# A change to a kernel

A Trainium2 kernel in raw Bass. Each change is traced through the code before it is run; then its result is given, and at the end why.

## The inputs

From the reference program:

~~~python
D_MODEL = 1024
BATCH = 1
SEQ = 256
DEPTH = 2
D_FF = 2816
FFN_RESID = 0.5
EPS = 1e-6
GM_WIDTH = 512
GM_GROUPS = 4
GM_GROUP_DIM = GM_WIDTH // GM_GROUPS
GM_CHUNK = 128
MLA_HEADS = 8
MLA_Q_RANK = 384
MLA_KV_RANK = 256
MLA_NOPE = 64
MLA_ROPE = 32
MLA_QK_DIM = MLA_NOPE + MLA_ROPE
MLA_V = 64
MLA_WIDTH = MLA_HEADS * MLA_V
ROPE_THETA = 10000.0
Q_BLOCK = 128
SSD_HEADS = 8
SSD_HEAD_DIM = 64
SSD_INNER = SSD_HEADS * SSD_HEAD_DIM
SSD_GROUPS = 2
SSD_STATE = 128
SSD_CONV = 4
SSD_CHUNK = 128
SSD_CONV_DIM = SSD_INNER + 2 * SSD_GROUPS * SSD_STATE
N_BRANCH = 3
BRANCH_WIDTH = 512
IN_WIDTHS = (2 * GM_WIDTH, MLA_Q_RANK, MLA_KV_RANK, MLA_ROPE, SSD_INNER, SSD_CONV_DIM, SSD_HEADS, N_BRANCH * D_MODEL)
IN_COLS = sum(IN_WIDTHS)
IN_OFFSETS = tuple(int(v) for v in np.cumsum(IN_WIDTHS)[:-1])
GRID_W = 64
CTX_LEN = 256
N_MIXERS = 4
MIX_RET, MIX_NAT, MIX_POOL, MIX_SWA = 0, 1, 2, 3
N_RET = len(range(MIX_RET, DEPTH, N_MIXERS))
NEG_INF = -1e30
ROPE_BASE = 10000.0
def setup_inputs(seed=0):
    out = dict(first_inputs(seed))
    for name, value in second_inputs(seed + 1).items():
        if name != "x":
            out[name + "_2"] = value
    return out
def setup_inputs(seed=0):
    import zlib
    import numpy as np
    out = dict(_drawn_inputs(seed))
    spreads = {}
    factors = {'gm_v_norm': 7.884,
     'mla_q_norm': 8.0,
     'mla_kv_norm': 6.185,
     'mla_q_gain': 8.0,
     'mla_k_gain': 8.0,
     'ssd_conv_b': 3.112,
     'b_mod_2': 6.347,
     'norm_g_2': 8.0,
     'ret_gn_g_2': 8.0,
     'nat_rpb_2': 64.0,
     'final_norm_g_2': 8.63}
    for name, (base, spread) in spreads.items():
        noise = np.random.default_rng([zlib.crc32(name.encode()), seed]).standard_normal(out[name].shape)
        drawn = base * np.exp(spread * noise) if base else spread * noise
        out[name] = jnp.asarray(drawn.astype(out[name].dtype))
    for name, factor in factors.items():
        out[name] = (out[name] * factor).astype(out[name].dtype)
    return out
~~~

## The kernel

This version passes the check below. Parts that the changes do not touch are left out, as marked.

~~~python
from contextlib import ExitStack
import concourse.bass as bass
from concourse import mybir
F32 = mybir.dt.float32
F32R = mybir.dt.float32r
I32 = mybir.dt.int32
ALU = mybir.AluOpType
ACT = mybir.ActivationFunctionType
AX = mybir.AxisListType.X
P = 128
D = 1024
KD = D // P
# ... lines 13 to 27 left out
RINGS = {"all": ALL, "short": SHORT, "long": LONG, "turned": TURNED, "values": VALUES, "pairs": PAIRS, "downs": DOWNS,
         "turns": TURNS, "mods": MODS, "params": PARAMS}
NRAW = 3
NSPLIT = 4
SLAB = 2048
PART = SLAB // 2
GATES_OF = {("g1", 0): 0, ("g1", 1): 1}
BEHIND_DOWN = {("mx", 0), ("mx", 1), ("f1", 1), ("f2", 0), ("f2", 1), ("g2", 0), ("g1", 0), ("r",), ("g1", 1), ("n",), ("last",)}
# ... lines 36 to 42 stand in the diff
def last_tile(name):
    return 3 if NEXT_T[name] == 512 else 1
def scaled_by(name, t):
    if name in (("f1", 0), ("last",)) or t != last_tile(name):
        return (("dve", 0, 512), ("act", 512, 512))
    return (("dve", 0, 256), ("dve", 256, 256), ("dve", 512, 256), ("act", 768, 256))
def scaled_part(name, t, k):
    return [c <= k * P < c + n for _, c, n in scaled_by(name, t)].index(True)
def tile_order(name, T):
    return (2, 3, 0, 1) if name == ("g1", 0) else tuple(range(T // P))
PARTS = 9
MOD_PARTS = {("f1", 0): (0, 1), ("f2", 0): (2, 3), ("f1", 1): (4, 5), ("f2", 1): (6, 7),
             ("g1", 0): (8, 9, 10), ("g2", 0): (11, 12, 13), ("g1", 1): (14, 15, 16, 17)}
# ... lines 56 to 62 left out
C_IDENT, C_U, C_CAUSAL, C_ONES, C_NAT, C_FREQ, C_FLIP, C_END = (
# ... lines 64 to 68 left out
KINDS = {
    "pe": {"projected": "xbc dtp zp uvp cqp ckvp gp bp qp kvp wop rqp rkp rvp rgp rwp nqp nkp nvp nwp",
           "turned": "turn ty xst bt wst qkt cols modtp", "scores": "sc rap", "probs_turned": "ptp nptp", "neighbour_scores": "nsp",
           "attended": "op nop rop", "scan_sums": "csb csp cbp spp", "scan_out": "yd stp yo"},
    "act": {"projection_kept": "xr z uv cq ckv xs btok q kv rqc rkc rv rg Y0 nq nk nv gate_rows",
            "columns_hi": "xv xh yh qkT pT rah", "gate_row": "grow", "parameters": "sincos lge alog scc_half scc", "mod_rows": "modrow",
            "lows_kept": "glow ulow", "probs": "pr npr", "probs_kept": "npT", "attended_hi": "yna", "scan": "cv dte expE expc st wexp", "squares": "ssa xn qkq"},
    "dve": {"parameters": "cols_copied angles lgx lg ctx_ready modc", "columns_hi": "xhv", "columns_lo": "xT yT ral rvl", "attended_lo": "yn",
# ... lines 77 to 79 left out
            "residual": "X X3 sgg nt Y Yg", "mean_square": "ms", "gate_cols": "gcol", "norm_cols": "aff wT", "sums_kept": "gsum usum"},
    "pool": {"rstd": "rstd", "three_heads": "Yg X3", "padding": "xr0", "keys_rope": "kpe", "bias": "nbias"},
# ... lines 82 to 84 left out
class Ledger:
    def __init__(self, nc, ctx, known):
        self.nc, self.ctx, self.known = nc, ctx, known
        self.events, self.count, self.sems = {}, {}, {}
        self.bank_of, self.freed, self.params = {}, {}, 16
# ... lines 90 to 101 left out
    def all_params(self):
        return self.known.params if self.known else 16
# ... lines 104 to 108 left out
    def inc(self, stage, *key, also=(), frees=None):
        name = f"{self.name}_{KIND.get((self.name, stage), stage)}"
        n = self.l.count[name] = self.l.count.get(name, 0) + 1
        for event in ((stage, *key), *also):
            self.l.events[event] = (name, n)
        if frees is not None:
            self.l.freed[frees] = (name, n)
        return self.l.sem(name), 1
    def at(self, *event):
        return self.l.value(event)
# ... lines 119 to 121 left out
    def add(self, key, src, kt, n, by_columns=False):
# ... lines 123 to 132 left out
class Modulation:
    def __init__(self, slabs, w):
        self.halves, self.loads, self.steps, self.sums, self.rows, self.turns, self.columns = [], {}, {}, {}, {}, {}, {}
        for name, parts in MOD_PARTS.items():
            first, base = slabs.index[name, "gate", 0], len(self.halves)
            point = [mod_point(name, len(parts), i) for i in range(KD * len(parts))]
            for i, at in enumerate(point):
                c, k = parts[i // KD], i % KD
                q = base + i // 2
                if k % 2 == 0:
                    l, part = divmod(c, PARTS)
                    src = w["w_mod_2"][l][P * k:P * k + 2 * P, D * part:D * part + D]
# ... lines 145 to 154 left out
    def rows(m, k0, kt, c0, n):
        return m[k0 * P:(k0 + kt) * P, c0:c0 + n].rearrange("(k p) n -> p k n", p=P)
# ... lines 157 to 207 left out
        for i, part in enumerate("qk"):
            s.add(("r" + part, h), rows(m, 0, KD, 1024 * i + 256 * h, 256), KD, 256, by_columns=True)
        for i, part in enumerate("vg"):
# ... lines 211 to 217 left out
    for i, part in enumerate("qk"):
# ... lines 219 to 227 left out
def build(nc, w, consts, out, known):
    slabs = plan(w)
    mods = Modulation(slabs, w)
    with ExitStack() as ctx:
# ... lines 232 to 246 left out
        X = place("X", [P, 4, D])
        cols = place("cols", [P, 4, P])
# ... lines 249 to 272 left out
        rowt = arena("rowt", [P, 4, P], 24 * KB)
# ... lines 274 to 331 left out
        Y = arena("Y", [P, 4, D], 54 * KB)
        rt = arena("rt", [P, 2, 512], 70 * KB)
        gbm = arena("gbm", [P, 2, D], 30 * KB)
# ... lines 335 to 347 left out
        ident = cst[:, C_IDENT:C_IDENT + P]
        upper = cst[:, C_U:C_U + P]
        ones = cst[:, C_ONES:C_ONES + P]
        banks = ctx.enter_context(nc.psum_tensor("bank", [P, BANKS, 512], F32))
        bank = [banks[:, i, :] for i in range(BANKS)]
# ... lines 353 to 355 left out
        def unit(*key):
            return bank[L.known.bank_of[key]] if L.known else bank[0]
# ... lines 358 to 363 left out
        def col(table, row, n=1):
# ... lines 365 to 385 left out
        ROWS = (114, 104, 88, 72)
# ... lines 387 to 389 left out
        def stripe(t, n, l):
            return t[:, l, n * 512:(n + 1) * 512]
        def mirrored(a):
            return a.rearrange("p (a c) -> p a c", c=64)[:, :, ::-1]
        def view(tile, key):
            _, _, kt, n, _ = slabs.items[slabs.index[key]]
            return tile[:, 0:kt * n].rearrange("p (k n) -> p k n", n=n)
        def part_views(key, part):
            i = slabs.part_index[key, part]
            _, _, k0, kt, c0, n = slabs.parts[i]
            src = view(raw[slabs.index[key] % NRAW], key)[:, k0:k0 + kt, c0:c0 + n]
            hi, lo = (t[i % NSPLIT][:, 0:kt * n].rearrange("p (k n) -> p k n", n=n) for t in (whi, wlo))
            return src, hi, lo
# ... lines 403 to 412 left out
        def _(sp):
            e = Signals(L, "sp")
            def slab_range(a, b):
                for s in range(a, b):
                    key, src, _, _, _ = slabs.items[s]
                    if s >= NRAW:
                        old, _, _, _, parts = slabs.items[s - NRAW]
                        sp.wait_ge(*e.at("hi", old, parts - 1))
# ... lines 421 to 433 left out
            for t in range(2):
                sp.dma_start(X[:, t, :], w["x"][0, t * P:(t + 1) * P, :]).then_inc(L.sem(f"x{t}_landed"), 16)
# ... lines 436 to 438 left out
            dst, src = next(row_loads())
            sp.dma_start(dst, src).then_inc(L.sem("gains_landed"), 16)
# ... lines 441 to 443 left out
            sp.dma_start(X[:, 2:4, :], w["ctx_2"][0].rearrange("(t p) n -> p t n", p=P)).then_inc(L.sem("ctx_landed"), 16)
# ... lines 445 to 453 left out
        def _(pe):
            e = Signals(L, "pe")
            def new(*key, ring="all"):
                u = RINGS[ring][L.units[ring] % len(RINGS[ring])]
                L.units[ring] += 1
                L.bank_of[key] = u
                if u in L.held:
                    pe.wait_ge(*L.reader_of(L.held[u]))
                L.held[u] = key
                return bank[u]
# ... lines 464 to 486 left out
            def split_ready(key, part):
                pe.wait_ge(*e.at("hi", key, part))
                pe.wait_ge(*e.at("lo", key, part))
                return part_views(key, part)[1:]
            def feature_major_arriving(key, T, units, xh, xl, norm, ring):
                w = {0: split_ready(key, 0)}
                held = [new(*u, ring=ring) for u in units]
                for k in range(KD):
                    pe.wait_ge(*e.at("xT", norm, k))
                    for mc in range(2):
# ... lines 497 to 503 left out
                        if k == KD - 1:
                            also = [("used", key, mc)]
                            if len(units) == 2 or mc == 1:
                                m.then_inc(*e.inc(*units[mc % len(units)], also=also))
                            else:
                                m.then_inc(*e.inc(*also[0]))
# ... lines 510 to 515 left out
            def feature_pairs(key, u, norm=None):
                w, ps = {}, {}
                def begun(mc):
                    pe.wait_ge(*e.at("hi", key, mc))
                    w[mc] = part_views(key, mc)[1:]
                    ps[mc] = new(*u, mc, ring="pairs")
                if norm:
                    order = [(0, 0), (0, 1), (1, 0), (1, 1)] + [(mc, k) for k in range(2, KD) for mc in range(2)]
# ... lines 524 to 529 left out
                for mc in range(2):
# ... lines 531 to 539 left out
                    else:
                        m.then_inc(*e.inc(*u, also=[("used", key, mc)]))
            def feature_major(key, T, units, xh, xl, norm=None, ring="all"):
# ... lines 543 to 546 left out
                for mc in range(2):
# ... lines 548 to 554 left out
                    if T == 512 or mc == 1:
                        m.then_inc(*e.inc(*units[u], also=[("used", key, mc)]))
# ... lines 557 to 559 left out
            def rows_by(key, name, ps, xh, xl, k0, total, parts=None, hidden=None, norm=None, ring="all"):
                tiles = sorted(ps)
                for part in parts or range(slabs.items[slabs.index[key]][4]):
# ... lines 563 to 567 left out
                    for t in tiles:
# ... lines 569 to 575 left out
                        if last:
                            m.then_inc(*e.inc(*name, t, also=[("used", key, part)] if t == tiles[-1] else []))
# ... lines 578 to 581 left out
            def rows_by_tile(keys, name, ps, xh, xl, k0, total, ring="all", ahead_of_tile=lambda t: None):
                tiles = sorted(ps)
                for t in tiles:
# ... lines 585 to 588 left out
                    for key in keys:
                        for part in range(slabs.items[slabs.index[key]][4]):
# ... lines 591 to 599 left out
                            if k == total:
                                m.then_inc(*e.inc(*name, t, also=used))
# ... lines 602 to 611 left out
            def turn_in(name, T):
                order, ps = tile_order(name, T), []
                if name == ("g1", 0):
                    groups = order[:2], order[2:3], order[3:]
                else:
                    groups = (order[:-1], order[-1:]) if name in BEHIND_DOWN else (order,)
                for tiles in groups:
                    for half in range(2):
                        ks = range(4 * half, 4 * half + 4)
                        if len(ps) < KD:
                            ps += [new("turn", name, k, ring="turns" if T == 256 or name == ("g1", 0) else "all") for k in ks]
                        for t in tiles:
                            if half == 0 and t in (order[0], order[-1]):
                                o = order[-1] * P
                                for _ in range(KEEP_BUSY[name][0 if t == order[0] else 1]):
                                    pe.transpose(ps[0][:, o:o + P], ident, ident)
                            for k in ks:
                                pe.wait_ge(*e.at("xn", name, t, scaled_part(name, t, k)))
                                for _ in range(1 + (KEEP_BUSY[name][2] if t == order[-1] and k == KD - 1 else 0)):
                                    m = pe.transpose(ps[k][:, t * P:(t + 1) * P], xn[:, t, k * P:(k + 1) * P], ident)
                                if t == order[-1]:
                                    m.then_inc(*e.inc("turn", name, k))
            def turn_y(name, src, chunks, T, ready, ring="all"):
                per = 512 // T
                for u in range((chunks + per - 1) // per):
                    ps = new("ty", name, u, ring=ring)
                    for j in range(per):
# ... lines 639 to 641 left out
                        for t in tiles_of(T):
                            pe.wait_ge(*e.at(*ready, t))
                            m = pe.transpose(ps[:, j * T + t * P:j * T + (t + 1) * P],
                                             src[:, t, c * P:(c + 1) * P], ident)
                    m.then_inc(*e.inc("ty", name, u))
            def gate_row(l):
                pe.wait_ge(*e.at("gcol", l))
                ps = new("growp", l)
                m = pe.transpose(ps[0:48, 0:P], gcol, ident)
                m.then_inc(*e.inc("growp", l))
            def ffn(name, T):
                turn_in(name, T)
                L.units["pairs"] = 0
                if name == ("g1", 0):
                    L.units["all"] = 0
                for g in range(GROUPS):
                    for half, part in enumerate(("gate", "up")):
                        if g == 9 and half == 1 and name in GATES_OF:
                            gate_row(GATES_OF[name])
                        first = name if g + half == 0 else None
                        if T == 256:
                            feature_pairs((name, part, g), (part, name, g), first)
                        else:
                            feature_major((name, part, g), T, [(part, name, g, i) for i in range(2)], *xT[T], norm=first)
                        if name == ("f1", 0) and g + half == 0:
# ... lines 667 to 670 left out
                ring = "downs" if T == 256 else "all"
                for n in range(2):
                    ps = dict.fromkeys(tiles_of(T))
                    k0 = 0
                    for d in range(6 if n == 0 else 4):
                        k0 = rows_by((name, "down", n, d), ("down", name, n), ps, *hv, k0, KF,
# ... lines 677 to 695 stand in the diff
                nm = ("mx", l)
                def project(name, units, norm=None, ring="all"):
                    token_major([((name, l), 0), ((name, l), 1)], units, range(2), *xT[256], norm=norm, ring=ring)
                def gate_banks(br, n):
                    return {t: new("gp", l, br, n, t, ring="long" if br else "all") for t in range(2)}
                def gate_part(br, n, ps, part):
# ... lines 702 to 709 left out
                def scan_sums(c):
                    pe.wait_ge(*e.at("daU", l, c))
                    for h2 in range(2):
                        ps = new("csb", l, c, h2, ring="values" if c else "all")
                        m = pe.matmul(ps[:, :], ones, E_[:, 4 * h2:4 * h2 + 4, :], start=True, stop=True)
                        m.then_inc(*e.inc("csb", l, c, h2))
                    ps = new("csp", l, c, ring="turned" if c else "all")
# ... lines 717 to 719 left out
                    ps = new("cbp", l, c, ring="turned" if c else "all")
# ... lines 721 to 724 left out
                def scan_inside(c):
                    pe.wait_ge(*e.at("MT", l, c))
                    ps = new("yd", l, c, ring="short" if c else "all")
# ... lines 728 to 731 left out
                def head_turned(h):
# ... lines 733 to 735 left out
                    ps = new("qkt", l, h, ring="short")
                    for i in range(2):
                        for t in range(2):
                            m = pe.transpose(ps[0:QK, 256 * i + t * P:256 * i + (t + 1) * P],
                                             qk[:, t, 8 * i + h, :], ident)
                    m.then_inc(*e.inc("qkt", l, h))
                def attention(i):
                    if -1 <= i < HEADS - 1:
                        head_turned(i + 1)
                    if 0 <= i < HEADS:
                        h = i
                        pe.wait_ge(*e.at("qkT", l, h))
                        ps, a = new("sc", l, h, ring="short"), qkT[h % 3]
# ... lines 749 to 751 left out
                    if 1 <= i <= HEADS:
                        h = i - 1
                        pe.wait_ge(*e.at("pr", l, h))
                        ps = new("ptp", l, h, ring="short")
                        for j in range(3):
                            m = pe.transpose(ps[:, j * P:(j + 1) * P], pr[:, h % 2, j * P:(j + 1) * P], ident)
# ... lines 758 to 783 left out
                for k in range(2):
                    wh, wl = split_ready(("kv", l), k)
                    for n, t in ps:
                        m = mm3(ps[n, t][:, :], ckTh[:, k, t * P:(t + 1) * P], ckTl[:, k, t * P:(t + 1) * P],
                                wh[:, 0, n * 512:(n + 1) * 512], wl[:, 0, n * 512:(n + 1) * 512], k == 0, k == 1)
                        if k == 1:
                            also = [("used", ("kv", l), 1)] if n + t == 2 else []
                            m.then_inc(*e.inc("kvp", l, n, t, also=also))
# ... lines 792 to 974 left out
            def pair_attended(p):
# ... lines 976 to 980 left out
                ps = new("nop", p, ring="values")
# ... lines 982 to 990 left out
            for i in range(2, 20):
# ... lines 992 to 995 left out
                if i == 17:
                    pe.wait_ge(*e.at("yn", 3))
                    nw[0] = {t: new("nwp", 0, t, ring="short") for t in range(2)}
                    rows_by((("nw", 0), 0), ("nwp", 0), nw[0], *xT[256], 0, 8)
                if i == 18:
                    nw[1] = {t: new("nwp", 1, t, ring="short") for t in range(2)}
# ... lines 1002 to 1008 left out
            ffn(("g2", 1), 256)
        FIRST = {(f, l): ((f, l), "gate", 0) for f in ("f1", "f2", "g1", "g2") for l in range(DEPTH)}
# ... lines 1011 to 1013 left out
        def first_slab(until, name):
            if name in FIRST:
                until(slabs.part_index[FIRST[name], 1])
# ... lines 1017 to 1028 left out
                ahead(until, (name, "down", n, d))
        @block.scalar
        def _(act):
            e = Signals(L, "act")
            split = [0]
            def until(s):
                while split[0] <= min(s, len(slabs.parts) - 1):
# ... lines 1036 to 1042 stand in the diff
                    if i >= NSPLIT:
                        act.wait_ge(*e.at("used", *slabs.parts[i - NSPLIT][0:2]))
                    nc.scalar.activation(hi, src, ACT.Copy).then_inc(*e.inc("hi", key, part))
            A = nc.scalar.activation
            squared = []
            def squares(name, t, n):
                act.wait_ge(*e.at("X", name, t, n))
                if squared:
                    act.wait_ge(*e.at(*squared[-1]))
                squared.append(("ssa", name, t, n))
                A(junk_a[:, :], stripe(X, n, t), ACT.Square, scale=D ** -0.5,
                  accum_out=small[:, 4 * n + t:4 * n + t + 1]).then_inc(*e.inc("ssa", name, t, n))
            def first_squares(name, T):
                for t in range(T // P):
                    if squared_on_act(name, t):
                        squares(name, t, 0)
            def norm(name, T):
                def scaled(t):
                    act.wait_ge(*e.at("rstd", name, t))
                    if name == ("last",):
                        act.wait_ge(*e.at("by_gain", t))
                        A(fo[:, t, OUT[1]], fo[:, t, OUT[1]], ACT.Copy, scale=small[:, 8 + t:9 + t])\
                            .then_inc(*e.inc("out_row", t, 1))
                        return
                    for i, (engine, c, n) in enumerate(scaled_by(name, t)):
                        if engine == "act":
                            A(xn[:, t, c:c + n], X[:, t, c:c + n], ACT.Copy, scale=small[:, 8 + t:9 + t])\
# ... lines 1070 to 1081 stand in the diff
                if name == ("f1", 0):
                    squares(name, 1, 1)
                    for t in order:
                        scaled(t)
                    return
                for t in order:
                    if name == ("g1", 0) and t == 2:
                        act.wait_ge(*e.at("used", (("f2", 1), "down", 1, 3), 1))
                    if scales and name in BEHIND_DOWN:
                        scaled(scales.pop())
                    if t % 2 and (name, t) != (("g1", 0), 3):
                        squares(name, t, 1)
                    if scales:
                        scaled(scales.pop())
                    scales.append(t)
                first_slab(until, name)
                scaled(scales.pop())
            def turned(name, T, gain, bias):
                xTh = xT[T][0]
                act.wait_ge(*e.at("aff", name))
                if not bias:
                    for k in range(KD):
# ... lines 1104 to 1111 stand in the diff
                    for who in range(T // 256):
                        m = A(xn[:, 2 * who:2 * who + 2, k * P:(k + 1) * P],
                              unit("turn", name, k)[:, 256 * who:256 * who + 256].rearrange("p (t c) -> p t c", c=P),
                              ACT.Identity, scale=gain(k, who), bias=bias(k, who))
                    m.then_inc(*e.inc("xv", name, k, frees=("turn", name, k)))
            def turned_y(name, chunks, T, dst, gain=None):
                per = 512 // T
# ... lines 1119 to 1129 left out
            def mod_rows(name, at):
                if (name, at) in mods.rows:
# ... lines 1132 to 1134 left out
                    if name == ("g2", 0):
# ... lines 1136 to 1146 left out
            def short_hidden(name):
# ... lines 1148 to 1150 left out
                for g in range(GROUPS):
# ... lines 1152 to 1157 left out
                    if name == ("f1", 0):
# ... lines 1159 to 1166 left out
            def ffn(name, T, nxt):
                if T == 256:
                    short_hidden(name)
                for g in range(GROUPS if T == 512 else 0):
                    for i in range(2):
# ... lines 1172 to 1174 left out
                        if (g * (T // 256) + i) >= 2:
                            g2, i2 = divmod(g * (T // 256) + i - 2, T // 256)
                            act.wait_ge(*e.at("hidden", name, g2, i2))
# ... lines 1178 to 1202 left out
            def parameters(g):
                if g == 0:
                    act.wait_ge(*e.at("cols_copied", 2))
                    A(scc[:, :, 0], cols[:, 2, CC:CC + 8], ACT.Silu).then_inc(*e.inc("scc_half", 0))
                    A(scc[:, :, 1], cols[:, 2, CC + 8:CC + 16], ACT.Silu).then_inc(*e.inc("scc"))
# ... lines 1208 to 1376 left out
            for dst, src in list(row_loads())[1:GAIN_LOADS]:
                act.dma_start(dst, src).then_inc(L.sem("norms_landed"), 16)
# ... lines 1379 to 1405 left out
            def first_rows(n):
                for t in range(4):
                    act.wait_ge(*e.at("rwp", 0, n, t))
                    A(stripe(Y, n, t), unit("rwp", 0, n, t)[:, :], ACT.Copy).then_inc(*e.inc("Y0", n, t, frees=("rwp", 0, n, t)))
# ... lines 1410 to 1497 left out
            for n in range(2):
                for half in range(2):
                    ahead(until, (("nv", n), half))
                for t in range(4):
                    act.wait_ge(*e.at("nvp", n, t))
                    A(stripe(nv, n, t), unit("nvp", n, t)[:, :], ACT.Copy).then_inc(*e.inc("nv", n, t, frees=("nvp", n, t)))
# ... lines 1504 to 1510 left out
            first_squares(("g2", 1), 256)
            block_two_ffn("g2", 1, 2, 256, ("last",))
            norm(("last",), 256)
        @block.vector
        def _(dve):
# ... lines 1516 to 1522 left out
            def until(s):
                while split[0] <= min(s, len(slabs.parts) - 1):
                    key, part = slabs.parts[split[0]][0:2]
                    split[0] += 1
                    src, hi, lo = part_views(key, part)
                    dve.wait_ge(*e.at("hi", key, part))
                    nc.vector.tensor_tensor(lo, src, hi.bitcast(F32), ALU.subtract).then_inc(*e.inc("lo", key, part))
            V = nc.vector
            TT, TS, STT = V.tensor_tensor, V.tensor_scalar, V.scalar_tensor_tensor
            def sumsq(dst, a, junk):
                return V.tensor_tensor_reduce(junk, a, a, 1.0, 0.0, ALU.mult, ALU.add, dst)
            def rstd_asked(name, src, n, width):
                TS(src, src, 1.0 / width, EPS, ALU.mult, ALU.add).then_inc(*e.inc("ms", name))
            def rstd(name, src, n, width):
                rstd_asked(name, src, n, width)
                dve.wait_ge(*e.at("rstd", name))
            def squares(name, t, n):
                dve.wait_ge(*e.at("X", name, t, n))
                a = stripe(X, n, t)
                link(V.tensor_tensor_reduce(junk_v[:, :], a, a, 1.0 / D, 0.0, ALU.mult, ALU.add,
                                            small[:, 4 * n + t:4 * n + t + 1]))
            def first_squares(name, T):
                for t in range(T // P):
                    if not squared_on_act(name, t):
                        squares(name, t, 0)
            def mean_square(name, t):
                if squared_on_act(name, t):
                    dve.wait_ge(*e.at("ssa", name, t, 1))
                STT(small[:, t:t + 1], small[:, t:t + 1], EPS, small[:, 4 + t:5 + t], ALU.add, ALU.add)\
                    .then_inc(*e.inc("ms", name, t))
            def context_squares():
                nm = ("g1", 0)
                dve.wait_ge(L.sem("ctx_landed"), 16)
                V.memset(small[:, 2:4], 0.0).then_inc(*e.inc("ctx_ready", also=[
                    ("X", nm, t, n) for t in (2, 3) for n in range(2)]))
                dve.wait_ge(*e.at("ctx_ready"))
                for n in range(2):
                    squares(nm, 2, n)
                for t in (2, 3):
                    mean_square(nm, t)
            def norm(name, T, rows=None, tiles=4):
                def scaled(t):
                    if t % 2 and (name, t) != (("g1", 0), 3) and name not in (("g2", 0), ("f1", 0)):
                        mean_square(name, t)
                    dve.wait_ge(*e.at("rstd", name, t))
                    for i, (engine, c, n) in enumerate(scaled_by(name, t)):
                        if engine == "dve":
                            TS(xn[:, t, c:c + n], X[:, t, c:c + n], small[:, 8 + t:9 + t], None, ALU.mult)\
# ... lines 1571 to 1584 stand in the diff
                    first_slab(until, name)
                    return
                if name == ("f1", 0):
                    squares(name, 0, 1)
                    for t in order:
                        mean_square(name, t)
                    dve.wait_ge(*e.at("first_cols"))
                    V.tensor_copy(cols[:, 0, 0:16], unit("first_cols")[:, 0:16])\
                        .then_inc(*e.inc("cols_copied", "first", also=[("aff", name)], frees=("first_cols",)))
# ... lines 1594 to 1602 stand in the diff
                    if name == ("g1", 0) and t == 2:
                        dve.wait_ge(*e.at("used", (("f2", 1), "down", 1, 3), 1))
                    if scales and name in BEHIND_DOWN:
                        scaled(scales.pop())
                    if rows and t < tiles:
                        rows(t)
                    if t % 2 == 0 and t < tiles:
                        squares(name, t, 1)
                        mean_square(name, t)
                    if scales:
                        scaled(scales.pop())
                    scales.append(t)
                scaled(scales.pop())
                if T == 512:
                    first_slab(until, name)
            def turned(name, T, gain, bias):
                xTh, xTl = xT[T]
                if bias:
# ... lines 1621 to 1625 left out
                    for k in range(KD):
                        dve.wait_ge(*e.at("xv", name, k))
                        V.tensor_copy(tc(xTh, k), xn[:, 0:T // P, k * P:(k + 1) * P]).then_inc(*e.inc("xhv", name, k))
# ... lines 1629 to 1631 left out
                    first_slab(until, name)
                    return
                for k in range(KD):
# ... lines 1635 to 1637 left out
                    if k == (1 if name[0] == "mx" else KD - 1):
                        first_slab(until, name)
# ... lines 1640 to 1657 left out
            def mod_half(name, at, who):
                for c, k, q in mods.steps.get((name, at), ()):
# ... lines 1660 to 1668 left out
                    if who:
                        m.then_inc(*e.inc("mod_step", c, k, also=[("mod_read", q)] if k % 2 else []))
                if who:
                    mod_columns(name, at)
            def mod_steps(name, at):
                for c, k, q in mods.steps.get((name, at), ()):
# ... lines 1675 to 1684 left out
                    m.then_inc(*e.inc("mod_step", c, k, also=[("mod_read", q)] if k % 2 else []))
# ... lines 1686 to 1743 left out
            def ffn(name, T, l=0, j=0, whos=(), nxt=None):
# ... lines 1745 to 1769 left out
                def rows(t, n=1):
                    dve.wait_ge(*e.at("down", name, n, t))
                    ps = unit("down", name, n, t)
                    if not whos:
                        STT(stripe(X, n, t), ps[:, :], 0.5, stripe(X, n, t), ALU.mult, ALU.add)\
                            .then_inc(*e.inc("X", nxt, t, n, frees=("down", name, n, t)))
                    else:
                        dve.wait_ge(*e.at("gb", name))
                        TT(sg[:, t % 2, :], ps[:, :], stripe(gb, n, t // 2), ALU.mult)\
                            .then_inc(*e.inc("sgg", name, n, t, frees=("down", name, n, t)))
                        dve.wait_ge(*e.at("sgg", name, n, t))
                        TT(stripe(X, n, t), sg[:, t % 2, :], stripe(X, n, t), ALU.add)\
                            .then_inc(*e.inc("X", nxt, t, n))
                for n in range(2):
                    for d in range(6):
                        down_ahead(until, name, n, d)
                        mod_steps(name, 22 + 6 * n + d)
                        if n == 1 and d == 1:
                            first_squares(nxt, NEXT_T[nxt])
                            if nxt == ("g1", 0):
                                context_squares()
                    if n == 0:
                        for t in tiles_of(T):
# ... lines 1793 to 1803 stand in the diff
                link(TS(a, cst[:, C_FREQ:C_FREQ + 16], bsum[:, 4 + t:5 + t], None, ALU.mult))
                link(TS(r, a, 1.0 / TWO_PI, None, ALU.mult))
                link(TS(r, r, 12582912.0, None, ALU.add))
                link(TS(r, r, -12582912.0, None, ALU.add))
                for c in (TP1, TP2, TP3):
                    link(STT(a, r, -c, a, ALU.mult, ALU.add))
                link(TS(cs16[:, t, 1, :], a, -1.0, None, ALU.mult))
# ... lines 1811 to 1813 left out
            def log1p(x, s, y, q):
                link(TS(s, x, 2.0, None, ALU.add))
                link(V.reciprocal(s, s))
# ... lines 1817 to 1823 left out
            def parameters(g):
# ... lines 1825 to 1827 left out
                elif g == 1:
                    dve.wait_ge(L.sem("small_landed"), L.all_smalls())
                    link(V.tensor_copy(bsum[:, 4:6], bsum[:, 0:2].bitcast(I32)))
# ... lines 1831 to 1848 left out
            gain1 = lambda row: (lambda k, who: col(0, row + k))
# ... lines 1850 to 1854 left out
            def mixers(l, rows):
# ... lines 1856 to 1875 left out
                def convolution(i):
                    dve.wait_ge(*e.at("xr", l, i))
                    for tap in range(4):
                        for ch in (2 * i, 2 * i + 1):
                            wc = col(1, CVW + 32 * l + 8 * tap + ch)
                            src = xr[:, ch, tap:tap + 256]
# ... lines 1882 to 1944 left out
                def merge(br, n):
                    for t in range(2):
# ... lines 1947 to 1952 left out
                        else:
# ... lines 1954 to 1956 left out
                            TT(stripe(merged, n, t), tmp[:, t, :], stripe(merged, n, t), ALU.add)\
                                .then_inc(*e.inc("merged", l, br, n, t, also=[("mg", l, n, t)] if br == 2 else []))
# ... lines 1959 to 1961 left out
                def scan_differences(c):
# ... lines 1963 to 1968 left out
                    V.tensor_copy(csc, unit("csp", l, c)[:, 0:16]).then_inc(*e.inc("csc", l, c, frees=("csp", l, c)))
# ... lines 1970 to 1974 left out
                    for h2 in range(2):
# ... lines 1976 to 1978 left out
                        m.then_inc(*e.inc("diff_half", l, c, h2, also=[("diff", l, c)], frees=("csb", l, c, h2)))
# ... lines 1980 to 2014 left out
                def attention(i, key, part):
# ... lines 2016 to 2027 left out
                    if 2 <= i < HEADS + 2:
# ... lines 2029 to 2034 left out
                        m.then_inc(*e.inc("yb_head", l, h, also=[("yb", l, 0), ("yb", l, 1)], frees=("op", l, h)))
# ... lines 2036 to 2132 left out
                def rows(t, n=1):
                    dve.wait_ge(*e.at("wop", l, n, t))
                    TT(stripe(X, n, t), unit("wop", l, n, t)[:, :], stripe(X, n, t), ALU.add)\
                        .then_inc(*e.inc("X", ("f2", l), t, n, frees=("wop", l, n, t)))
# ... lines 2137 to 2167 left out
            def rotated(part, dst, h):
# ... lines 2169 to 2181 left out
                m.then_inc(*e.inc("rope", h, part, also=[("rqk", h)], frees=("r" + part + "p", h, 0)))
                L.freed[("r" + part + "p", h, 1)] = L.events[("rope", h, part)]
                dve.wait_ge(*e.at("rope", h, part))
            def decays(h):
                if h:
                    dve.wait_ge(*e.at("ra", h - 1, 2))
                V.tensor_scalar(WX[:, :, 1, :], dist, 0.0, lgs[:, 2, h:h + 1], ALU.max, ALU.mult)
                link(V.tensor_scalar(wtmp[:, :, 1, :], dist, 0.0, lgs[:, 4, 4 + h:5 + h], ALU.min, ALU.mult))
# ... lines 2190 to 2203 left out
            def normalised(h):
                for t in range(5):
                    if t < 4:
                        o = 144 + 16 * (t % 2)
                        dve.wait_ge(*e.at("rop", h, t))
                        link(V.bn_stats(small[:, o:o + 6], unit("rop", h, t)[:, :]))
                        link(V.bn_aggr(small[:, o + 6:o + 8], small[:, o:o + 6]))
# ... lines 2211 to 2221 left out
                turned_y(("r", h), 4, 512, *rY(h), lambda c: col(1, GN + 4 * h + c))
            def row(h, t, n):
                dve.wait_ge(*e.at("rwp", h, n, t))
                dve.wait_ge(*(e.at("Y0", n, t) if h == 1 else e.at("Y", h - 1, n, t)))
                TT(stripe(Y, n, t), unit("rwp", h, n, t)[:, :], stripe(Y, n, t), ALU.add)\
                    .then_inc(*e.inc("Y", h, n, t, frees=("rwp", h, n, t)))
# ... lines 2228 to 2233 stand in the diff
                    .then_inc(*e.inc("Yg", 3, n, t, frees=("rwp", 3, n, t)))
                dve.wait_ge(*e.at("Yg", 3, n, t))
                gated(t, n, "X", ("g2", 0))
            for h in range(4):
                rotated("q", rq, h)
                if h == 1:
# ... lines 2240 to 2255 left out
                if h > 1:
                    for t in range(4):
                        row(h - 1, t, 0)
                if h:
# ... lines 2260 to 2263 left out
                    for t in range({1: 0, 2: 4, 3: 2}[h]):
                        row(h - 1, t, 1)
                    turned_out(h)
            for t in range(2, 4):
                row(2, t, 1)
# ... lines 2269 to 2273 left out
            rows = block_two_ffn("g2", 0, 2, 512, (0, 1), ("g1", 1), rows)
            rows = block_two_ffn("g1", 1, 0, 512, (0, 1), ("n",), rows)
# ... lines 2276 to 2283 left out
            def step(i):
                if i < 16:
# ... lines 2286 to 2288 left out
                    for s in range(2):
                        dve.wait_ge(*e.at("nsp", i, s))
                        m = V.tensor_reduce(small[:, o + s:o + s + 1], unit("nsp", i, s)[:, 256:512], AX, ALU.max)
# ... lines 2292 to 2298 left out
                if 1 <= i < 17:
                    o = 128 + 16 * ((i - 1) % 4)
                    dve.wait_ge(*e.at("npr", i - 1, 1))
                    V.reciprocal(small[:, o + 6:o + 8], small[:, o + 4:o + 6]).then_inc(*e.inc("nrs", i - 1))
# ... lines 2303 to 2326 left out
            def rows(t, n=1):
                dve.wait_ge(*e.at("nwp", n, t))
                dve.wait_ge(*e.at("gb", ("n",)))
                if n or t:
                    dve.wait_ge(*e.at("X", ("g2", 1), (t + 1) % 2, n if t else 0))
                TT(nt[:, :], unit("nwp", n, t)[:, :], stripe(gbn, n, 0), ALU.mult).then_inc(*e.inc("nt", n, t, frees=("nwp", n, t)))
                dve.wait_ge(*e.at("nt", n, t))
                TT(stripe(X, n, t), stripe(X, n, t), nt[:, :], ALU.add).then_inc(*e.inc("X", ("g2", 1), t, n))
# ... lines 2335 to 2354 left out
            dve.wait_ge(*e.at("X", nm, 1, 1))
# ... lines 2356 to 2359 left out
        def _(pool):
            e = Signals(L, "pool")
            minus_half = bsum[:, 8:9]
            def rstd(name, dst, src, n):
                pool.wait_ge(*e.at("ms", name))
                nc.gpsimd.tensor_tensor(dst, src, minus_half.to_broadcast([P, n]), ALU.pow).then_inc(*e.inc("rstd", name))
# ... lines 2366 to 2370 left out
            def small_loads():
                n = 0
                def first(dst, src):
                    pool.dma_start(dst, src).then_inc(L.sem("small_landed"), 16)
# ... lines 2375 to 2396 left out
            for dst, src in loads:
                pool.dma_start(dst, src).then_inc(L.sem("params_landed"), 16)
            L.params = 16 * len(loads)
            norm(("f1", 0), 256)
            small_loads()
            for l in range(DEPTH):
                if l:
                    norm(("f1", l), 256)
# ... lines 2405 to 2409 left out
                pool.wait_ge(*e.at("modtp", MOD_PARTS["f1", l][-1]))
# ... lines 2411 to 2430 left out
            norm(("g1", 0), 512)
            gate_rows_out(0)
            gate(("g1", 0), gb, 0, 0, 2, ("up", ("g1", 0), GROUPS - 1, 1))
            norm(("r",), 512)
            pool.dma_start(rcst[:, :], consts["rcst"]).then_inc(L.sem("rcst_landed"), 16)
            for h in range(4):
                if h == 3:
                    gate(("r",), gbm, 0, 1, 2, ("ra", 3, 2))
                for t in range(4):
                    o = 144 + 16 * (t % 2)
                    rstd(("ro", h, t), small[:, o + 8:o + 9], small[:, o + 7:o + 8], 1)
            def three_heads(t, n):
                y, x = stripe(Y, n, t), stripe(X, n, t)
                pool.wait_ge(*e.at("Y", 2, n, t))
                nc.gpsimd.tensor_tensor(y, y, stripe(gbm, n, t // 2), ALU.mult).then_inc(*e.inc("Yg", 2, n, t))
# ... lines 2446 to 2454 stand in the diff
            gate_rows_out(1)
            gate(("g1", 1), gb, 1, 0, 2, ("up", ("g1", 1), GROUPS - 1, 1))
            norm(("n",), 512)
            rpb = w["nat_rpb_2"]
            after = [("nqp", 3), ("nkp", 1, 1), ("nkp", 3, 1), ("nvp", 0, 3)]
            for q4 in range(4):
# ... lines 2461 to 2472 left out
            norm(("g2", 1), 256)
            gate(("g2", 1), gb, 1, 2, 1, ("up", ("g2", 1), GROUPS - 1))
            pool.wait_ge(*e.at("gsum", ("g2", 1), GROUPS - 1))
# ... lines 2476 to 2484 left out
def constants():
# ... lines 2486 to 2494 left out
    first = np.clip(c - 8, 0, 48)
    k = np.arange(64)
    inside = (k[None, :] >= first[:, None]) & (k[None, :] < first[:, None] + 16)
# ... lines 2498 to 2509 left out
def kernel(**inputs):
# ... lines 2511 to 2526 left out
    _, ledger = written(None)
    nc, _ = written(ledger)
    r = _run(nc, [arrays], core_ids=[0])
    return r.results[0]["out_dram"]
~~~

## The check

Each version is built for the chip and then run in the instruction-level simulator with its race detector on. The run must end, and the outputs must be finite and agree with the reference within bounds. A version can fail by a data race, a semaphore race, a deadlock, NaN or inf, wrong values, a read of memory that it has not written, or a refusal by the build. The simulator fills memory that was never written with NaN and refuses most reads of bytes that still belong to an earlier tile.

## Change 1, to the kernel above

~~~diff
--- before.py
+++ after.py
@@ -36,7 +36,7 @@
 NEXT_T = {("mx", 0): 256, ("f1", 1): 256, ("mx", 1): 256, ("f2", 0): 256, ("f2", 1): 256, ("g1", 0): 256, ("r",): 512,
           ("g2", 0): 512, ("g1", 1): 512, ("n",): 512, ("g2", 1): 256, ("last",): 256}
 KEEP_BUSY = {("mx", 0): (0, 8, 3), ("mx", 1): (0, 8, 3), ("f2", 0): (0, 10, 0), ("f2", 1): (0, 10, 0), ("f1", 1): (0, 8, 2),
-             ("g1", 0): (0, 0, 10), ("r",): (0, 6, 10), ("g2", 0): (0, 5, 10), ("g1", 1): (0, 6, 10), ("n",): (0, 6, 10),
+             ("g1", 0): (0, 0, 10), ("r",): (0, 6, 10), ("g2", 0): (0, 0, 10), ("g1", 1): (0, 6, 10), ("n",): (0, 6, 10),
              ("g2", 1): (14, 6, 0), ("f1", 0): (8, 2, 0)}
 def squared_on_act(name, t):
     return t % 2 == 1 or name == ("g2", 0)
@@ -677,19 +677,19 @@
                                      hidden=(lambda k: ("hidden", name, k // 2, T // 256 - 1)) if n == 0 else None, ring=ring)
                         mod_sums(name, 22 + 6 * n + d, T)
                 rows_by_tile([(name, "down", 1, d) for d in (4, 5)], ("down", name, 1), ps, *hv, k0, KF, ring=ring)
-            def turn_rows(i):
-                ps = new("cols", i, ring="params")
-                m = pe.transpose(ps[:, 0:ROWS[i]], rowt[0:ROWS[i], i, :], ident[0:ROWS[i], 0:ROWS[i]])
-                m.then_inc(*e.inc("cols", i))
             def turn_parameters():
                 pe.wait_ge(L.sem("cst_landed"), 16)
                 pe.wait_ge(L.sem("params_landed"), L.all_params())
                 pe.wait_ge(L.sem("norms_landed"), 16 * (GAIN_LOADS - 1))
+                ps = new("cols", ring="params")
                 for i in (1, 2, 3, 0):
-                    turn_rows(i)
+                    m = pe.transpose(ps[:, i * P:i * P + ROWS[i]], rowt[0:ROWS[i], i, :], ident[0:ROWS[i], 0:ROWS[i]])
+                m.then_inc(*e.inc("cols"))
             pe.wait_ge(L.sem("ident_landed"), 16)
+            first_columns = new("first_cols")
+            for _ in range(12):
+                pe.transpose(first_columns[:, P:2 * P], ident, ident)
             pe.wait_ge(L.sem("gains_landed"), 16)
-            first_columns = new("first_cols")
             m = pe.transpose(first_columns[:, 0:16], rowt[0:16, 0, :], ident[0:16, 0:16])
             m.then_inc(*e.inc("first_cols"))
             def mixers(l):
@@ -1036,7 +1036,7 @@
                     i = split[0]
                     key, part = slabs.parts[i][0:2]
                     split[0] += 1
-                    if i == 0:
+                    if i < 2:
                         continue
                     src, hi, _ = part_views(key, part)
                     act.wait_ge(*arrival(key))
@@ -1070,12 +1070,13 @@
                                 .then_inc(*e.inc("xn", name, t, i))
                 order, scales = tile_order(name, T), []
                 if name == ("g2", 0):
-                    for t in order:
-                        if t >= 2:
-                            scaled(t - 2)
-                        if t == 3:
-                            scaled(2)
-                        squares(name, t, 1)
+                    squares(name, 0, 1)
+                    squares(name, 1, 1)
+                    scaled(0)
+                    squares(name, 2, 1)
+                    scaled(1)
+                    squares(name, 3, 1)
+                    scaled(2)
                     first_slab(until, name)
                     scaled(3)
                     return
@@ -1104,8 +1105,6 @@
                         act.wait_ge(*e.at("turn", name, k))
                         A(xTh[:, k, :], unit("turn", name, k)[:, 0:256], ACT.Copy, scale=gain(k, 0))\
                             .then_inc(*e.inc("xh", name, k))
-                        if name == ("f1", 0) and k == 2:
-                            first_slab(until, name)
                     return
                 for k in range(KD):
                     act.wait_ge(*e.at("turn", name, k))
@@ -1571,14 +1570,15 @@
                                 .then_inc(*e.inc("xn", name, t, i))
                 order, scales = tile_order(name, T), []
                 if name == ("g2", 0):
-                    for t in order:
-                        if t >= 2:
-                            scaled(t - 2)
-                        if t == 3:
-                            mean_square(name, 2)
-                        rows(t)
-                        if t in (1, 2):
-                            mean_square(name, t - 1)
+                    rows(0)
+                    rows(1)
+                    mean_square(name, 0)
+                    rows(2)
+                    mean_square(name, 1)
+                    scaled(0)
+                    scaled(1)
+                    mean_square(name, 2)
+                    rows(3)
                     scaled(2)
                     mean_square(name, 3)
                     scaled(3)
@@ -1594,9 +1594,10 @@
                     for t in order:
                         scaled(t)
                     key = slabs.items[0][0]
-                    src, hi, _ = part_views(key, 0)
                     dve.wait_ge(*arrival(key))
-                    V.tensor_copy(hi, src).then_inc(*e.inc("hi", key, 0))
+                    for part in range(2):
+                        src, hi, _ = part_views(key, part)
+                        V.tensor_copy(hi, src).then_inc(*e.inc("hi", key, part))
                     dve.wait_ge(*e.at("cols_copied", "first"))
                     return
                 for t in order:
@@ -1793,11 +1794,11 @@
                             rows(t, 0)
                 return rows
             def columns(i):
-                dve.wait_ge(*e.at("cols", i))
+                dve.wait_ge(*e.at("cols"))
                 also = [("aff", (n, l)) for n in ("f1", "mx", "f2") for l in range(DEPTH)][1:] if i == 0 else []
                 first = 16 if i == 0 else 0
-                V.tensor_copy(cols[:, i, first:ROWS[i]], unit("cols", i)[:, first:ROWS[i]])\
-                    .then_inc(*e.inc("cols_copied", i, also=also, frees=("cols", i)))
+                V.tensor_copy(cols[:, i, first:ROWS[i]], unit("cols")[:, i * P + first:i * P + ROWS[i]])\
+                    .then_inc(*e.inc("cols_copied", i, also=also, frees=("cols",) if i == 0 else None))
             def angles(t):
                 a = cs16[:, t, 0, :]
                 r = small[:, 144:160]
@@ -2228,6 +2229,13 @@
             def gated(t, n, stage, key):
                 TT(stripe(X, n, t), stripe(X, n, t), stripe(Y, n, t), ALU.add).then_inc(*e.inc(stage, key, t, n))
             def rows(t, n=1):
+                if n == 1 and t < 2:
+                    row(3, t, n)
+                    dve.wait_ge(*e.at("Y", 3, n, t))
+                    TT(stripe(Y, n, t), stripe(Y, n, t), stripe(gbm, n, t // 2), ALU.mult).then_inc(*e.inc("Yg", 3, n, t))
+                    dve.wait_ge(*e.at("Yg", 3, n, t))
+                    gated(t, n, "X", ("g2", 0))
+                    return
                 dve.wait_ge(*e.at("rwp", 3, n, t))
                 dve.wait_ge(*e.at("X3", "r", t, n))
                 TT(stripe(Y, n, t), unit("rwp", 3, n, t)[:, :], stripe(gbm, n, t // 2), ALU.mult)\
@@ -2446,9 +2454,10 @@
                 pool.wait_ge(*e.at("Yg", 2, n, t))
                 nc.gpsimd.tensor_tensor(x, x, y, ALU.add).then_inc(*e.inc("X3", "r", t, n))
             pool.wait_ge(*e.at("gb", ("r",)))
-            for n in range(2):
-                for t in range(4):
-                    three_heads(t, n)
+            for t in range(4):
+                three_heads(t, 0)
+            for t in (3, 2):
+                three_heads(t, 1)
             norm(("g2", 0), 512)
             gate(("g2", 0), gb, 0, 2, 2, ("up", ("g2", 0), GROUPS - 1, 1))
             norm(("g1", 1), 512)
~~~

### Trace

1. The hunks in order.
- `KEEP_BUSY[("g2", 0)]` goes from (0, 5, 10) to (0, 0, 10): five filler transposes fewer.
- PE `turn_parameters`: one PSUM unit `("cols",)` replaces four; one increment. `first_cols` is taken earlier and gets 12 filler transposes.
- ACT `until`: skips parts 0 and 1 instead of part 0.
- ACT `norm(("g2", 0))`: `squares` and `scaled` reordered.
- ACT `turned`: `first_slab` at `k == 2` for `("f1", 0)` removed.
- DVE `norm(("g2", 0))`: `rows`, `mean_square`, `scaled` reordered.
- DVE `norm(("f1", 0))`: writes `hi` for parts 0 and 1 of slab 0.
- DVE `columns(i)`: reads `unit("cols")` at `i * P`; frees only at `i == 0`.
- DVE `rows(t, 1)` for t < 2: new path over `Y`, `gbm`, `X`.
- POOL: `three_heads` drops (0, 1) and (1, 1); order (3, 1), (2, 1).

2. Fillers for `("g2", 0)`. The removed transposes write `ps[0][:, o:o + P]` and carry no wait or increment. The real transpose of the last tile writes those columns afterwards, so no data or count is lost.

3. The `cols` bank. With `ROWS = (114, 104, 88, 72)` the columns are 128:232, 256:344, 384:456 and 0:114, disjoint and under 512. The single increment sits on the last transpose. The Trainium skill, "TensorE: Matmul & The Clock Gate", states that matmuls start and end in program order, so it covers all four. Nothing accumulates, so cleared written-bits do no harm. The transposes use 104, 88, 72 and 114 rows, each starting at partition 0, so no two sit in different row positions. DVE reads 128:232 for i = 1 and 16:114 for i = 0, all written.

4. Is the bank freed too early? The free is tied to `columns(0)`. The call order of `columns` is left out. PE's order is (1, 2, 3, 0), and the `also` list of `i == 0` releases the `aff` events. If 0 is the last call, the counted increment on the in-order DVE queue covers the three earlier reads. If another call follows, the next `new` on that bank could overwrite under a read. This stays open. The "params" ring now hands out one unit instead of four; `new` still waits on `L.reader_of(L.held[u])` for any earlier holder.

5. Fillers in `first_cols`. They read `ident` after `pe.wait_ge(L.sem("ident_landed"), 16)` and write columns 128:256. The real transpose writes 0:16 after `gains_landed`. DVE reads 0:16 after `dve.wait_ge(*e.at("first_cols"))`, which follows all 13 transposes. It is still the first unit taken, so bank numbers hold.

6. `hi` of part 1. `part_views` maps part index i to slot `i % 4`: slots 0 and 1, first use. The source is `raw[0]` after `dve.wait_ge(*arrival(key))`. ACT used the same `arrival(key)` for every part, so it covers part 1. The old `first_slab` reached `part_index[(("f1", 0), "gate", 0), 1]`, which is index 1 when slab 0 is that gate slab; ACT now skips it, so the removed call had nothing left to do. Its waits were `arrival(key)` only, since 1 < `NSPLIT`. Readers: DVE `until` waits on `("hi", key, part)` before `lo`; PE `begun(mc)` and `split_ready` wait on it; SP waits on `("hi", old, parts - 1)` before refilling `raw[0]` at s = 3. All resolve through the ledger to the DVE count. ACT at i = 4, 5 waits on `used` of parts 0, 1, which follows those reads. No cycle arises: the copy's own wait is on the DMA alone, and the DVE waits ahead of it (`ssa`, `first_cols`, `rstd`) need no `hi`.

7. ACT and DVE for `("g2", 0)`, run together. `squared_on_act` is true for all t.
- DVE `rows(0)`, `rows(1)` give X0, X1. ACT `squares` 0 and 1 follow.
- DVE `mean_square(0)` waits on `ssa` 0; POOL gives `rstd` 0; ACT `scaled(0)` runs.
- DVE `rows(2)`; ACT `squares(2)`; DVE `mean_square(1)` needs `ssa` 1, already issued.
- DVE `scaled(0)`, `scaled(1)` wait on `rstd` 0, 1; `name` is excluded from the inner `mean_square`.
- `mean_square(2)` needs `ssa` 2, which precedes ACT `scaled(1)`. `rows(3)`, ACT `squares(3)`, `scaled(2)`, `mean_square(3)`, `scaled(3)` close the chain.
`ms` still rises in order 0, 1, 2, 3. POOL reaches `norm(("g2", 0), 512)` after `three_heads(3, 1)` and `(2, 1)`, which need `Y 2 1 t`, issued by DVE before `rows(0)`. Every wait has an earlier producer.

8. Does `xn` overwrite something still read? DVE `scaled(0)`, `scaled(1)` now precede `rows(3)`, which waits on `rwp 3 1 3`. Before, `rows(3)` came after `scaled(1)` as well (t = 3: `scaled(1)`, `mean_square(2)`, `rows(3)`). `scaled(0)` moves later, behind `rows(2)`. On ACT, `scaled(0)` still follows `squares(1)` and `scaled(1)` still follows `squares(2)`; `scaled(2)` moves behind `squares(3)`. No `xn` write moves ahead of a wait.

9. New `rows(t, 1)`, t = 0, 1. `row(3, t, 1)` waits on `rwp 3 1 t` and `Y 2 1 t`. Those exist: at h = 3, `range(2)` issues `row(2, 0, 1)` and `row(2, 1, 1)`. It frees `("rwp", 3, 1, t)`. The multiply waits on `Y 3 1 t`; `gated` waits on `Yg 3 1 t`. The value is X + (Y2 + rwp3)·gbm, equal to the old X + Y2·gbm + rwp3·gbm. POOL no longer touches those stripes, so nothing is added twice. `Y` and `Yg` were already DVE stages.

10. The path drops `dve.wait_ge(*e.at("X3", "r", t, n))`. What did it order? First, the read of `gbm`, which POOL gates by `pool.wait_ge(*e.at("gb", ("r",)))`. The new path has no `gb` wait. The n = 0 rows come earlier on DVE: `first_squares(("g2", 0))` on ACT needs `X ("g2", 0) t 0`, made only by `rows(t, 0)`. Those take the old path and wait on `X3 r t 0`, which POOL raises after its `gb` wait. So DVE has observed the whole `gb` event before `rows(0, 1)`. The calls are in lines 2269 to 2273, left out; the default `n=1` and the pattern in `ffn` put n = 0 first. Second, the last write of `stripe(X, 1, t)` and its earlier reads by the `("r",)` norm. These precede the PE projections that lead to `rwp 3 1 t`, on which DVE waits.

11. POOL's changed order. `rows(2)` waits on `X3 r 2 1`, now the last of six; the count also covers (3, 1). `rows(3)` waits on its own event. A GpSimd read of `gbm` beside a DVE read is SBUF read against read. The Trainium skill, "SBUF — State Buffer", describes the shared port as blocking, not corrupting. The stripes written concurrently differ in t or in n.

12. Weighing. No printed line shows a certain fault. The open point is the free of `cols` at `i == 0`, safe if 0 is called last, as PE's order suggests. The riskiest new access is the read of `gbm` without a `gb` wait; `dve.wait_ge(*e.at("X3", "r", t, n))` in the n = 0 rows closes it. The forecast is a pass, with a data race as the next most likely result.

Verdict before the run: it passes the check (chance of passing: 77 in 100).

### Result

The version passed the check.

## Why change 1 passed

A near version failed with a data race:

~~~text
PsumBankConflict: PSUM bank conflict (core 0): DVE READ(bank) and the earlier PE WRITE(bank) both use PSUM bank 6, partitions 0-31, and nothing orders them: the earlier instruction is PE instruction #75 and engine DVE is only synchronized with PE instructions through #72.
Prior Instruction I-1634 :  PE Matmult out=[dt.float32@bank_set+3072:[[4096, 128], [1, 114]]] in=[dt.float32@cst_60_set:[[592, 114], [1, 114]], dt.float32@rowt_78_set:[[512, 114], [1, 128]]] start_tensor_calc=True stop_tensor_calc=True is_transpose=True tile_size=(128, 128) tile_position=(0, 0)  update:S[pe_turned]++1
[cut]
~~~

From that version to this one:

~~~diff
--- before.py
+++ after.py
@@ -685,5 +685,5 @@
                 for i in (1, 2, 3, 0):
                     m = pe.transpose(ps[:, i * P:i * P + ROWS[i]], rowt[0:ROWS[i], i, :], ident[0:ROWS[i], 0:ROWS[i]])
-                    m.then_inc(*e.inc("cols", i))
+                m.then_inc(*e.inc("cols"))
             pe.wait_ge(L.sem("ident_landed"), 16)
             first_columns = new("first_cols")
@@ -1795,5 +1795,5 @@
                 return rows
             def columns(i):
-                dve.wait_ge(*e.at("cols", i))
+                dve.wait_ge(*e.at("cols"))
                 also = [("aff", (n, l)) for n in ("f1", "mx", "f2") for l in range(DEPTH)][1:] if i == 0 else []
                 first = 16 if i == 0 else 0
~~~

The weakest place was the merged `cols` unit: four transposes now write one PSUM bank, at columns 128:232, 256:344, 384:456 and 0:114, and DVE reads the same bank. The deciding rule, which the message enforces, is in the Trainium skill, "PSUM — Partial Sum Buffer": two engines on one bank and quadrant collide even at disjoint columns, so the guard goes by bank.

The near version kept `m.then_inc(*e.inc("cols", i))` inside the loop and `dve.wait_ge(*e.at("cols", i))` in `columns`. The message's PE write `bank_set+3072` is 6 × 512, bank 6 at column 0, and `[1, 114]` is `ROWS[0]`: the last transpose of `(1, 2, 3, 0)`, #75. DVE was synchronized only through #72, three back, likely the i = 1 transpose, which makes the reader likely `columns(1)`. The kernel before the change had the same per-i waits, protected by a separate unit from `new("cols", i, ring="params")`.

This version increments once after the loop, `m.then_inc(*e.inc("cols"))`, and every `columns(i)` begins with `dve.wait_ge(*e.at("cols"))`. Matmuls end in program order, as step 3 cites, so that increment covers all four writes. Neither version was run on a chip.

The trace in hindsight. Step 3 decided it: the single increment on the last transpose covers all four writes. It never stated that disjoint columns of one bank still collide, which is why that increment is needed, and step 12 ranked the `gbm` read as riskiest instead of the shared bank. Step 4 rested on the left-out call order of `columns`, step 6 on the left-out `arrival` and slab order, step 10 on the left-out n = 0 calls. The pass settles these for the simulator only: no early reuse of the `cols` bank and no unordered `gbm` read was reported.

To carry over. When several PSUM units are merged into one bank and quadrant, and TensorE does not wait for the reader before its next write there, check that every reader waits for the last of these TensorE writes, not only the write of its own columns. Per-piece waits that were safe with separate banks no longer suffice.
